# A change to a kernel

A Trainium2 kernel in raw Bass. Each change is traced through the code before it is run; then its result is given, and at the end why.

## The inputs

From the reference program:

~~~python
D_MODEL = 1024
BATCH = 1
SEQ = 256
DEPTH = 1
D_RNN = 1024
RNN_BLOCKS = 16
RNN_BLOCK = D_RNN // RNN_BLOCKS
CONV_W = 4
RGLRU_C = 8.0
N_HEADS = 8
HEAD_DIM = 64
V_DIM = 2 * HEAD_DIM
ATT_QK = N_HEADS * 2 * HEAD_DIM
ATT_V = N_HEADS * V_DIM
Q_BLOCK = 128
N_BRANCH = 2
D_IN = 2 * D_RNN + 2 * ATT_QK + ATT_V + N_BRANCH * D_MODEL
NUM_BUCKETS = 32
MAX_EXACT = NUM_BUCKETS // 2
MAX_DISTANCE = 128
N_EXPERTS = 32
TOP_K = 4
D_FF = D_MODEL
SWIGLU_LIMIT = 7.0
SWIGLU_ALPHA = 1.702
MOE_BLOCK = 128
EPS = 1e-6
NEG_INF = -1e30
kernel_name = 'hybrid_rglru_diffattn_moe_block'
_drawn_inputs = setup_inputs
def setup_inputs(seed: int = 0) -> dict:
    key = jax.random.key(seed)
    ks = jax.random.split(key, 32)
    L = DEPTH
    def nrm(k, shape, scale):
        return jax.random.normal(k, shape, jnp.float32) * scale
    a0 = jax.random.uniform(ks[9], (L, D_RNN), jnp.float32, 0.9, 0.999)
    return {
        'x': nrm(ks[0], (BATCH, SEQ, D_MODEL), 1.0),
        'norm_mix_g': 1.0 + nrm(ks[1], (L, D_MODEL), 0.05),
        'w_in': nrm(ks[2], (L, D_MODEL, D_IN), D_MODEL ** -0.5),
        'conv_w': nrm(ks[3], (L, CONV_W, D_RNN), CONV_W ** -0.5),
        'conv_b': nrm(ks[4], (L, D_RNN), 0.02),
        'w_rg_a': nrm(ks[5], (L, RNN_BLOCKS, RNN_BLOCK, RNN_BLOCK), RNN_BLOCK ** -0.5),
        'b_rg_a': nrm(ks[6], (L, RNN_BLOCKS, RNN_BLOCK), 0.02),
        'w_rg_x': nrm(ks[7], (L, RNN_BLOCKS, RNN_BLOCK, RNN_BLOCK), RNN_BLOCK ** -0.5),
        'b_rg_x': nrm(ks[8], (L, RNN_BLOCKS, RNN_BLOCK), 0.02),
        'lru_lambda': jnp.log(a0) - jnp.log1p(-a0),
        'diff_lambda_q1': nrm(ks[10], (L, HEAD_DIM), 0.1),
        'diff_lambda_k1': nrm(ks[11], (L, HEAD_DIM), 0.1),
        'diff_lambda_q2': nrm(ks[12], (L, HEAD_DIM), 0.1),
        'diff_lambda_k2': nrm(ks[13], (L, HEAD_DIM), 0.1),
        'subln_g': 1.0 + nrm(ks[14], (L, V_DIM), 0.05),
        'rel_bias_table': nrm(ks[15], (NUM_BUCKETS, N_HEADS), 0.3),
        'w_proj_rnn': nrm(ks[16], (L, D_RNN, D_MODEL), D_RNN ** -0.5),
        'w_proj_att': nrm(ks[17], (L, ATT_V, D_MODEL), ATT_V ** -0.5),
        'w_out': nrm(ks[18], (L, D_MODEL, D_MODEL), D_MODEL ** -0.5),
        'norm_ffn_g': 1.0 + nrm(ks[19], (L, D_MODEL), 0.05),
        'w_router': nrm(ks[20], (L, D_MODEL, N_EXPERTS), D_MODEL ** -0.5),
        'b_router': nrm(ks[21], (L, N_EXPERTS), 0.01),
        'w_gate_e': nrm(ks[22], (L, N_EXPERTS, D_MODEL, D_FF), D_MODEL ** -0.5),
        'b_gate_e': nrm(ks[23], (L, N_EXPERTS, D_FF), 0.02),
        'w_up_e': nrm(ks[24], (L, N_EXPERTS, D_MODEL, D_FF), D_MODEL ** -0.5),
        'b_up_e': nrm(ks[25], (L, N_EXPERTS, D_FF), 0.02),
        'w_down_e': nrm(ks[26], (L, N_EXPERTS, D_FF, D_MODEL), D_FF ** -0.5),
        'b_down_e': nrm(ks[27], (L, N_EXPERTS, D_MODEL), 0.02),
        'norm_final_g': 1.0 + nrm(ks[28], (D_MODEL,), 0.05),
    }
def setup_inputs(seed=0):
    import zlib
    import numpy as np
    out = dict(_drawn_inputs(seed))
    spreads = {}
    factors = {'b_rg_a': 20.541,
     'b_rg_x': 14.037,
     'diff_lambda_q1': 4.374,
     'b_gate_e': 6.717,
     'b_up_e': 8.0,
     'b_down_e': 6.354,
     'b_router': 2.73}
    for name, (base, spread) in spreads.items():
        noise = np.random.default_rng([zlib.crc32(name.encode()), seed]).standard_normal(out[name].shape)
        drawn = base * np.exp(spread * noise) if base else spread * noise
        out[name] = __import__('jax').numpy.asarray(drawn.astype(out[name].dtype))
    for name, factor in factors.items():
        out[name] = (out[name] * factor).astype(out[name].dtype)
    return out
~~~

## The kernel

This version passes the check below. Parts that the changes do not touch are left out, as marked.

~~~python
import math
from contextlib import ExitStack
import numpy as np
import concourse.bass as bass
from concourse import mybir
F32 = mybir.dt.float32
BF16 = mybir.dt.bfloat16
I32 = mybir.dt.int32
ALU = mybir.AluOpType
ACT = mybir.ActivationFunctionType
AX_X = mybir.AxisListType.X
P = 128
D = 1024
KC = D // P
T = 256
TT = T // P
H = 8
HD = 64
VD = 128
RB = 64
NBUCKET = 32
NE = 32
TOPK = 4
JB = 64
JOBS = 52
MORE = JOBS - NE
BODY = 5
RING = 5
CH = 512
NQ = 2
KQ = KC // NQ
# ... lines 32 to 43 left out
COLUMN = {"xr": 0, "gr": D, "q": 2 * D, "k": 3 * D, "v": 4 * D, "g0": 5 * D, "g1": 6 * D}
STREAM = [(m, c) for m in MIX + ["prnn", "patt"] for c in range(D // CH)]
UNITS = [(m, c, b) for m, c in STREAM for b in range(2)]
PIECES = [(0, 0, CH), (0, CH, CH), (1, 0, CH), (1, CH, CH // 2), (1, CH + CH // 2, CH // 2)]
def unit(name, n=0):
    return [i for i, (m, _, _) in enumerate(UNITS) if m == name][n]
def units_through(i):
    return max(u for u, (m, c, _) in enumerate(UNITS) if (m, c) == STREAM[i]) + 1
def bucket_onehot():
    out = np.zeros((NBUCKET + 1, DIFFS), np.float32)
    half = NBUCKET // 2
    for m in range(DIFFS):
# ... lines 56 to 58 left out
        elif n < half:
            b = n
        else:
            b = min(half + int(math.log(n / half) / math.log(128 / half) * half), NBUCKET - 1)
# ... lines 63 to 67 left out
final_norm_loaded
bias_rows_loaded x_again_loaded residual_copied sums_opened out_stored
# ... lines 70 to 74 left out
scores_done scores_ready exps_done weights_ready weights_turned weights_out head_done head_out
heads_squared heads_summed heads_ms heads_std att_ready merged mixed
unit_done unit_out projection_out out_loaded_0 out_loaded_1 out_done router_scaled
mixed_squared mixed_ms mixed_std ffn_turned ffn_low_out ffn_high_out
# ... lines 79 to 88 stand in the diff
            return ctx.enter_context(nc.sbuf_tensor(name, shape, dt))
        def sem(name):
            return ctx.enter_context(nc.semaphore(name))
        WG = sb("w_gate_sb", [P, KC, D])
        WU = sb("w_up_sb", [P, KC, D])
        WD = sb("w_down_sb", [P, KC, D])
# ... lines 95 to 115 left out
        x2 = tile(8, TT)
        x2p = tile(10, TT)
        tb = tile(11)
        RING_2 = arena[:, 0:4, :].rearrange("p a n -> p (a n)").rearrange("p (k n) -> p k n", k=KC)
# ... lines 120 to 125 stand in the diff
        avT = [tile(4, 4, 1024, 512), tile(4, 4, 1536, 512)]
        gm, sg, uc, av = (arena[:, 5, 512 * n:512 * (n + 1)] for n in range(4))
        result = tile(10, TT)
        ys = [arena[:, 11, 0:512], arena[:, 11, 512:1024]]
        scat = arena[:, 11, D:D + 512].rearrange("p (h t n) -> p h t n", h=2, t=TT)
        junk = arena[:, 11, D + CH:D + 2 * CH]
# ... lines 132 to 140 left out
        under = arena[0:1, 11, 486:486 + MORE // (2 * BODY)]
# ... lines 142 to 144 left out
        ones = sb("ones", [P, T])
        iota_slot = sb("iota_slot", [P, 2 * JB])
# ... lines 147 to 155 left out
        g2T = sb("g2T", [P, NQ, KQ])
# ... lines 157 to 159 left out
        small = sb("small", [P, TT, 8])
# ... lines 161 to 163 left out
        st = sb("st", [P, 2, 12])
        jobi = sb("jobi", [1, 64], I32)
        scv = sc[:, :, :].rearrange("p a n -> p (a n)")
        bpart = scv.bitcast(BF16).rearrange("p (m n) -> p m n", m=3)
# ... lines 168 to 174 left out
        ohb = [pvT[:, b * JB // 2:(b + 1) * JB // 2].bitcast(BF16) for b in range(2)]
        edge = [ctx.enter_context(nc.psum_tensor(f"bank{i}", [P, 512], F32)) for i in (0, 1)]
        both = [ctx.enter_context(nc.psum_tensor(f"banks{i}", [P, 2, 512], F32)) for i in (2, 4)]
        last = [ctx.enter_context(nc.psum_tensor(f"bank{i}", [P, 512], F32)) for i in (6, 7)]
        bank = edge + [two[:, n, :] for two in both for n in range(2)] + last
# ... lines 180 to 183 left out
        def by_step(src):
            return src.rearrange("s (c p) -> s c p", c=KQ)
        def columns_of(src):
            return src.rearrange("s (p c) -> s c p", c=KQ)
        slot_place = [bank[5][:, 0:NE], bank[4][:, 0:NE]]
        turned_bank = [bank[6], bank[6], bank[7], bank[7], bank[6]]
        low_banks = [bank[2], bank[6]]
        out_weights = [wst[:, 0], WU[:, 0:KQ, :].rearrange("p a n -> p (a n)").rearrange("p (k n) -> p k n", k=KC)]
        scratch = nc.dram_tensor("bias_scratch", (H, DIFFS), F32, kind="Internal").ap()
        s = {n: sem(n) for n in SIGNALS}
# ... lines 194 to 199 stand in the diff
        def pair_turn(it, i, x):
            return it * (6 * BODY // RING * 16) + 16 * ((6 * i + x) // RING + 1)
        def broadcast(a, shape):
            return bass.AP(a.tensor, a.offset, [[0, P], [1, shape]])
        block = ctx.enter_context(nc.Block())
        @block.sync
        def _(eng):
            for t in range(TT):
                eng.dma_start(hn[:, t, :], A["x"][0, t * P:(t + 1) * P, :]).then_inc(s[f"x_loaded_{t}"], 16)
            eng.dma_start(gain[:, :], A["norm_mix_g"].rearrange("l (c p) -> (l c) p", p=P)).then_inc(s["gain_loaded"], 16)
            def chunk(i):
                m, c = STREAM[i]
                if m in COLUMN:
                    w, col = A["w_in"][0], COLUMN[m] + c * CH
                else:
                    w, col = A[{"prnn": "w_proj_rnn", "patt": "w_proj_att"}[m]][0], c * CH
                if i >= 2:
                    eng.wait_ge(s["unit_done"], units_through(i - 2))
                eng.dma_start(wst[:, i % 2], w[:, col:col + CH].rearrange("(k p) n -> p k n", p=P)
                              ).then_inc(chunk_loaded[i % 2], 16)
            chunk(0)
            for r, a in ((V_CONVB, A["conv_b"]), (V_LAM, A["lru_lambda"])):
                eng.dma_start(pv[r:r + KC, :], a.rearrange("l (c p) -> (l c) p", p=P)).then_inc(s["vectors_loaded"], 16)
            eng.dma_start(pv[V_CONVW:V_CONVW + 4 * KC, :], A["conv_w"].rearrange("l w (c p) -> (l w c) p", p=P)
                          ).then_inc(s["vectors_loaded"], 16)
            for r, a in ((V_BA, A["b_rg_a"]), (V_BX, A["b_rg_x"])):
                eng.dma_start(pv[r:r + KC, :], a.rearrange("l (c b) d -> (l c) (b d)", b=2)
                              ).then_inc(s["vectors_loaded"], 16)
            eng.dma_start(pv[V_SUB:V_SUB + 1, :], A["subln_g"]).then_inc(s["vectors_loaded"], 16)
            eng.dma_start(pv[V_FFN:V_FFN + KC, :], A["norm_ffn_g"].rearrange("l (c p) -> (l c) p", p=P)
                          ).then_inc(s["vectors_loaded"], 16)
            eng.dma_start(rel[0:NBUCKET, :], A["rel_bias_table"]).then_inc(s["rel_loaded"], 16)
            eng.dma_start(onehot, A["bucket_onehot"]).then_inc(s["onehot_loaded"], 16)
            chunk(1)
            for n, name in enumerate(["diff_lambda_q1", "diff_lambda_k1", "diff_lambda_q2", "diff_lambda_k2"]):
                eng.dma_start(lamv[:, n, :], broadcast(A[name], HD)).then_inc(s["lambda_vectors_loaded"], 16)
            eng.wait_ge(s["block_diagonals_cleared"], 1)
            for g, name in enumerate(["w_rg_a", "w_rg_x"]):
# ... lines 238 to 243 left out
            eng.dma_start(brb[:, :], broadcast(A["b_router"], NE)).then_inc(s["router_loaded"], 16)
# ... lines 245 to 253 left out
            def expert_load(m, slot, q, expert):
                rows = D // NQ
                src = A[m][0][expert, q * rows:(q + 1) * rows, :].rearrange("a (p k) n -> p (a k) n", p=P)
                eng.dma_start(ring[slot][:, q * KQ:(q + 1) * KQ, :], src).then_inc(half_loaded[slot][q], 16)
            def out_chunk(c):
                eng.dma_start(out_weights[c], A["w_out"][0][:, c * CH:(c + 1) * CH].rearrange("(k p) n -> p k n", p=P)
                              ).then_inc(s[f"out_loaded_{c}"], 16)
            for i in range(4, len(STREAM)):
                chunk(i)
                if i == 5:
                    eng.wait_ge(s["bias_rows_cleared"], 1)
                    for copy in range(3):
                        rows = slice(copy * NE, (copy + 1) * NE)
                        for m, name in enumerate(["b_gate_e", "b_up_e", "b_down_e"]):
                            eng.dma_start(brow[rows, m, :], A[name][0]).then_inc(s["bias_rows_loaded"], 16)
                if i == STREAM.index(("gr", 0)):
                    expert_load("w_gate_e", 0, 0, slice(0, 1))
                if i == STREAM.index(("gr", 1)):
                    expert_load("w_gate_e", 0, 1, slice(0, 1))
                if i == STREAM.index(("prnn", 0)):
                    out_chunk(1)
                if i == STREAM.index(("prnn", 1)):
                    eng.wait_ge(s["rnn_ready"], 1)
                    expert_load("w_gate_e", 2, 1, slice(1, 2))
                if i == STREAM.index(("patt", 1)):
                    eng.wait_ge(s["att_ready"], 4)
                    for t in range(TT):
                        eng.dma_start(x2[:, t, :], A["x"][0, t * P:(t + 1) * P, :]).then_inc(s["x_again_loaded"], 16)
                    expert_load("w_gate_e", 2, 0, slice(1, 2))
            eng.wait_ge(s["unit_done"], unit("patt", 1) + 1)
            out_chunk(0)
            expert_load("w_up_e", 3, 0, slice(1, 2))
            eng.wait_ge(s["bias_row_terms"], 13)
            expert_load("w_up_e", 1, 1, slice(0, 1))
            eng.wait_ge(s["unit_done"], unit("patt", 3) + 1)
            expert_load("w_down_e", 4, 1, slice(0, 1))
            eng.wait_ge(s["out_done"], 3)
            expert_load("w_down_e", 4, 0, slice(0, 1))
            eng.wait_ge(s["out_done"], len(PIECES))
            expert_load("w_up_e", 1, 0, slice(0, 1))
            eng.wait_ge(s["ffn_turned"], len(PIECES))
            eng.wait_ge(s["residual_copied"], len(PIECES))
            expert_load("w_up_e", 3, 1, slice(1, 2))
# ... lines 297 to 330 stand in the diff
            eng.memset(ident[:, :], 0.0).then_inc(s["identity_ready"], 1)
            eng.wait_ge(s["identity_ready"], 1)
            eng.affine_select(out=ident[:, :], in_=ident[:, :], compare_op=ALU.not_equal, fill=1.0, base=0,
                              pattern=[[-1, P]], channel_multiplier=1).then_inc(s["identity_ready"], 1)
# ... lines 335 to 339 left out
            eng.memset(ones[:, :], 1.0).then_inc(s["constants_ready"], 1)
            eng.wait_ge(s["constants_ready"], 2)
            eng.iota(iota_slot[:, :].rearrange("p (a b) -> p a b", a=2), [[0, 2], [1, JB]], base=1,
# ... lines 343 to 357 left out
            eng.tensor_copy(bpart, brow).then_inc(s["bias_row_terms"], 1)
            second, third = slice(NE, 2 * NE), slice(2 * NE, 3 * NE)
            for m in range(3):
                done = 1 + 4 * m
                eng.wait_ge(s["bias_row_terms"], done)
                eng.tensor_tensor(brest[second], brow[second, m, :], bpart[second, m, :], ALU.subtract)
                eng.tensor_tensor(brest[third], brow[third, m, :], bpart[third, m, :], ALU.subtract
                                  ).then_inc(s["bias_row_terms"], 1)
                eng.wait_ge(s["bias_row_terms"], done + 1)
                eng.tensor_copy(bpart[second, m, :], brest[second])
                eng.tensor_copy(bpart[third, m, :], brest[third]).then_inc(s["bias_row_terms"], 1)
                eng.wait_ge(s["bias_row_terms"], done + 2)
                eng.tensor_tensor(brest[third], brest[third], bpart[third, m, :], ALU.subtract
                                  ).then_inc(s["bias_row_terms"], 1)
                eng.wait_ge(s["bias_row_terms"], done + 3)
                eng.tensor_copy(bpart[third, m, :], brest[third]).then_inc(s["bias_row_terms"], 1)
            eng.wait_ge(s["bias_row_terms"], 13)
            eng.wait_ge(s["weights_turned"], H)
            eng.memset(tri, 1.0).then_inc(s["triangle_ready"], 1)
# ... lines 377 to 382 stand in the diff
                eng.wait_ge(s[f"x_loaded_{t}"], 16)
                eng.activation(tile(2 + t)[:, 0:4, :].rearrange("p a b -> p (a b)"), hn[:, t, :], ACT.Square,
                               scale=D ** -0.5, accum_out=small[:, t, 0:1]).then_inc(s["x_squared"], 1)
                eng.wait_ge(s["x_ms"], t + 1)
                eng.activation(small[:, t, 3:4], small[:, t, 2:3], ACT.Sqrt).then_inc(s["x_std"], 1)
            eng.wait_ge(s["gain_ready"], 1)
            for t in range(TT):
                eng.wait_ge(s["norm_turned"], 2 * t + 1)
                for c in range(KC // 2):
                    eng.activation(hT[:, c, t * P:(t + 1) * P], bank[2 + 2 * t][:, c * P:(c + 1) * P],
                                   ACT.Copy, scale=gainT[:, c:c + 1]
                                   ).then_inc(s["norm_low_ready"], 1)
            eng.wait_ge(s["softplus_in"], 1)
            eng.activation(sp[:, 1, :], sp[:, 0, :], ACT.Exp, scale=-1.0).then_inc(s["softplus_exp"], 1)
            eng.wait_ge(s["lambda_sums_ready"], 2)
            eng.activation(lam[:, 2:4], lam[:, 0:2], ACT.Exp).then_inc(s["lambda_exps_ready"], 1)
            def unit_out(u):
# ... lines 400 to 403 left out
                if m == "v":
                    ins = eng.activation(vS[:, b, c * CH:(c + 1) * CH], ps[:, :], ACT.Copy)
                elif m == "q":
                    eng.wait_ge(s["gates_done"], KC)
                    ins = eng.activation(qT[:, f:f + 2, ::-1], halves(ps), ACT.Copy, scale=HD ** -0.5)
                elif m in ("g0", "g1"):
                    ins = eng.activation((iT if m == "g0" else rT)[:, f:f + 2, :], halves(ps), ACT.Tanh, scale=0.5)
                else:
                    if m == "gr":
                        eng.wait_ge(s["scan_ready"], 1)
                    ins = eng.activation({"xr": xrT, "k": kT, "gr": xrT}[m][:, f:f + 2, :], halves(ps), ACT.Copy)
# ... lines 415 to 442 left out
            eng.activation(rT[:, :, :], rT[:, :, :], ACT.Sqrt).then_inc(s["multiplier_ready"], 1)
            def exps(h):
                b = h % 2
                eng.wait_ge(s["scores_ready"], h + 1)
                for n, (o, w) in enumerate(((0, 256), (256, 256), (512, 128), (640, 128))):
                    eng.activation(sc[:, b, o:o + w], sc[:, b, o:o + w], ACT.Exp, bias=st[:, b, n:n + 1],
                                   accum_out=st[:, b, 4 + n:5 + n]).then_inc(s["exps_done"], 1)
            def weights_out(h):
# ... lines 451 to 453 left out
                eng.activation(wT[:, :], bank[6][:, 0:384], ACT.Copy).then_inc(s["weights_out"], 1)
# ... lines 455 to 458 left out
            for step in range(12):
# ... lines 460 to 469 left out
                if step == 7:
                    eng.wait_ge(s["gelu_in"], 1)
                    eng.activation(xcT[:, :, :], xcT[:, :, :], ACT.Tanh, scale=GELU_B).then_inc(s["gelu_tanh"], 1)
# ... lines 473 to 475 left out
            eng.activation(orr[:, :, :], orr[:, :, :], ACT.Sqrt).then_inc(s["heads_std"], 1)
            def square(part, t, c, n, squared, junk):
                if n > 0:
                    eng.wait_ge(squared, n)
                eng.activation(junk, part, ACT.Square, scale=D ** -0.5,
                               accum_out=small[:, t, c:c + 1]).then_inc(squared, 1)
            def root(t, name):
                eng.wait_ge(s[f"{name}_ms"], t + 1)
                eng.activation(small[:, t, 3:4], small[:, t, 2:3], ACT.Sqrt).then_inc(s[f"{name}_std"], 1)
# ... lines 485 to 489 left out
            for n, (t, lo, wide) in enumerate(PIECES):
                part = x2[:, t, lo:lo + wide]
                eng.wait_ge(s["mixed"], n + 1)
                square(part, t, (0, 1, 0, 1, 5)[n], n, s["mixed_squared"], junk[:, 0:wide])
                if n in (0, 2):
                    eng.wait_ge(s["ffn_turned"], n + 1)
                    eng.activation(xT[:, 0:4, t * P:(t + 1) * P], quarters(turned_bank[n]), ACT.Copy
                                   ).then_inc(s["ffn_low_out"], 1)
                if n in (1, 4):
                    root(t, "mixed")
                q, first = lo // CH, lo % CH // KQ
                eng.activation(x2p[:, t, q * CH:(q + 1) * CH].rearrange("s (c p) -> s c p", c=KQ)[:, :, first:first + wide // KQ],
                               part.rearrange("s (p c) -> s c p", c=KQ), ACT.Copy).then_inc(s["residual_copied"], 1)
            eng.activation(st[:, 0, 0:1], ones[:, 0:1], ACT.Exp)
            for t in range(TT):
                exps_of_logits(t)
            eng.activation(st[:, 0, 1:2], ones[:, 0:1], ACT.Sigmoid)
            eng.wait_ge(s["table_turned"], 1)
            eng.activation(slotT, bank[3][0:NE, 0:T], ACT.Copy)
# ... lines 509 to 515 stand in the diff
                    eng.wait_ge(job["gate_ready"], n)
                    eng.activation(sg, gm, ACT.Sigmoid, scale=SWIGLU_ALPHA).then_inc(job["sigmoid"], 1)
                def activation_out(b):
                    eng.wait_ge(job["activation_turned"], it * (2 * BODY) + (2 * i + b + 2))
                    eng.activation(avT[b], quarters(bank[0 if b else 3]), ACT.Copy).then_inc(job["activation_out"], 1)
                def output_out(b):
                    ps = bank[1 if b else 3]
                    eng.wait_ge(job["down_done"], it * (2 * BODY) + (2 * i + b + 1))
                    eng.activation(by_step(ys[1 - b][JB:P]), columns_of(ps[JB:P, :]), ACT.Copy
                                   ).then_inc(job["output_half_out"], 1)
                    eng.activation(by_step(ys[b][0:JB]), columns_of(ps[0:JB, :]), ACT.Copy
                                   ).then_inc(job["output_out"], 1)
                sigmoid(0)
                activation_out(0)
                sigmoid(1)
                eng.wait_ge(job["scatter_turned"], it * BODY + (i + 2))
                eng.activation(scat, bank[3][:, :].rearrange("p (h t n) -> p h t n", h=2, t=TT), ACT.Copy
# ... lines 533 to 553 stand in the diff
            def link(ins):
                count[0] += 1
                ins.then_inc(dve_order, 1)
                eng.wait_ge(dve_order, count[0])
            for t in range(TT):
                eng.wait_ge(s["x_squared"], t + 1)
                eng.tensor_scalar(small[:, t, 2:3], small[:, t, 0:1], EPS, None, ALU.add).then_inc(s["x_ms"], 1)
                eng.wait_ge(s["x_std"], t + 1)
                link(eng.reciprocal(small[:, t, 4:5], small[:, t, 3:4]))
                eng.tensor_scalar(hn[:, t, :], hn[:, t, :], small[:, t, 4:5], None, ALU.mult
# ... lines 564 to 694 left out
            for copy in range(3):
                rows = slice(copy * NE, (copy + 1) * NE)
# ... lines 697 to 705 left out
            for n in range(4):
                two = slice(2 * n, 2 * n + 2)
# ... lines 708 to 714 left out
            def expert_onehot(b, n):
                eng.tensor_scalar(ohb[b], ones[:, 0:JB], ohj[:, n], None, ALU.mult).then_inc(job["expert_onehot"], 1)
            eng.wait_ge(s["merged"], 4)
            expert_onehot(0, slice(0, 1))
            def mean_square(t, name, count):
                eng.wait_ge(s[f"{name}_squared"], count)
                eng.tensor_scalar(small[:, t, 2:3], small[:, t, 0:1], small[:, t, 1:2], EPS, ALU.add, ALU.add
                                  ).then_inc(s[f"{name}_ms"], 1)
            def mix(n):
                t, lo, wide = PIECES[n]
                eng.wait_ge(s["out_done"], n + 1)
                part = x2[:, t, lo:lo + wide]
# ... lines 727 to 770 left out
            def input_in(q, ps, done, first=0, count=KQ):
                steps = slice(first, first + count)
                scale = g2T[:, q, steps].rearrange("p (c a) -> p c a", a=1).to_broadcast([P, count, P])
# ... lines 774 to 791 left out
            eng.tensor_tensor(small[:, 1, 2:3], small[:, 1, 6:7], small[:, 1, 5:6], ALU.add).then_inc(s["mixed_ms"], 1)
# ... lines 793 to 827 left out
            more = iota_job[0:3 * NE, 0:MORE]
# ... lines 829 to 846 left out
            turns = eng.value_load(jobi[0:1, JOBS:JOBS + 1], min_val=3, max_val=5)
            def one_pair(it, i, another=True):
                n = it * (2 * BODY) + 2 * i
                def column(m):
                    return bass.ds(n + m, 1)
                def gate_in(b):
                    eng.wait_ge(job["gate_done"], n + (b + 1))
                    eng.tensor_scalar(gm, bank[0][:, :], LIMIT, None, ALU.min).then_inc(job["gate_clamped"], 1)
                    eng.wait_ge(job["gate_clamped"], n + (b + 1))
                    eng.wait_ge(job["sigmoid"], n + (b + 1))
                    eng.tensor_tensor(gm, gm, sg, ALU.mult).then_inc(job["gate_ready"], 1)
                def up_in(b):
                    eng.wait_ge(job["up_done"], n + (b + 1))
                    eng.tensor_scalar(uc, bank[1][:, :], LIMIT, -LIMIT, ALU.min, ALU.max).then_inc(job["up_clamped"], 1)
                    eng.wait_ge(job["gate_ready"], n + (b + 2))
                    eng.wait_ge(job["up_clamped"], n + (b + 1))
                    eng.wait_ge(job["activation_turned"], n + (b + 1))
                    eng.scalar_tensor_tensor(out=av, in0=uc, scalar=1.0, in1=gm, op0=ALU.add, op1=ALU.mult
                                             ).then_inc(job["activation"], 1)
                gate_in(0)
                up_in(0)
                expert_onehot(1, column(1))
                eng.wait_ge(job["scatter_turned"], it * BODY + (i + 1))
                first = iota_slot[:, :].rearrange("p (a b) -> p a b", a=2)
                for t in range(TT):
                    blocks = selw[:, t, :].rearrange("p (a b) -> p a b", a=3)
                    eng.tensor_scalar(blocks[:, 0:3:2, :], first, jcol[:, t, column(0)], gcol[:, t, column(0)],
                                      ALU.is_equal, ALU.mult)
                    ins = eng.tensor_scalar(blocks[:, 1, :], iota_slot[:, 0:JB], jcol[:, t, column(1)],
                                            gcol[:, t, column(1)], ALU.is_equal, ALU.mult)
                ins.then_inc(job["weighted_selection"], 1)
                if another:
                    eng.wait_ge(job["gathered_high"], it * BODY + (i + 1))
                    for t in range(TT):
                        ins = select(t, [column(2), column(3)])
                    ins.then_inc(job["selection"], 1)
                gate_in(1)
                up_in(1)
                if another:
                    for q in range(NQ):
                        eng.wait_ge(job["gathered_high" if q else "gathered_low"], it * BODY + (i + 2))
                        input_in(q, bank[2], job["input_high" if q else "input_low"])
                        if q == 0:
                            eng.wait_ge(job["down_done"], n + 1)
                            expert_onehot(0, column(2))
            with eng.Fori(0, turns) as it:
# ... lines 893 to 912 stand in the diff
            eng.wait_ge(s["gain_loaded"], 16)
            eng.transpose(bank[7][:, 0:KC], gain[:, :], ident[0:KC, 0:KC]).then_inc(s["gain_turned"], 1)
            def turn(src, t, ready, turned):
                for half in range(2):
                    eng.wait_ge(ready[half], t + 1)
                    for c in range(4):
                        f = 4 * half + c
                        ins = eng.transpose(bank[2 + 2 * t + half][:, c * P:(c + 1) * P], src[:, t, f * P:(f + 1) * P],
# ... lines 921 to 924 left out
            def product(u, rhs=None, lhsT=None, ready=None):
# ... lines 926 to 936 left out
                if rhs is not None:
                    for n in range(2):
                        for k in range(KC):
                            if ready is not None and n == 0:
                                eng.wait_ge(*ready(k))
# ... lines 942 to 948 left out
            for n in range(4):
                product(unit("xr") + n, rhs=hT, ready=None if n else lambda k: (
# ... lines 951 to 977 left out
            def scores(h):
# ... lines 979 to 982 left out
                half = [slice(0, HD), slice(HD, P)]
# ... lines 984 to 1120 left out
            def block_of(turned, k):
                return turned[:, k % 4, (k // 4) * JB:(k // 4 + 1) * JB]
            def contraction(it, i, x, b, ps, q, between={}):
                w = ring[pair_slot(i, x)]
                eng.wait_ge(half_loaded[pair_slot(i, x)][q], pair_turn(it, i, x))
# ... lines 1126 to 1129 left out
                ins.then_inc(job["half_used"], 1)
            def down(it, i, x, b, ps, q):
                w = ring[pair_slot(i, x)]
                eng.wait_ge(half_loaded[pair_slot(i, x)][q], pair_turn(it, i, x))
                for k in range(q * KQ, (q + 1) * KQ):
                    ins = pair(ps, block_of(avT[b], k), w[:, k, :], swap=b, start=(k == 0), stop=False)
                ins.then_inc(job["half_used"], 1)
            def add_bias(b, row, ps, done, swap=0):
                pair(ps, ohb[b], bpart[:, row, :], swap=swap, start=False, stop=True).then_inc(job[done], 1)
# ... lines 1139 to 1142 left out
            def late_columns():
                for t in range(TT):
# ... lines 1145 to 1147 left out
                    eng.matmul(bank[2][:, o:o + MORE], ones[0:NE, 0:P], block64, start=False, stop=True)
# ... lines 1149 to 1155 left out
            eng.sem_inc(job["scatter_turned"], 1)
# ... lines 1157 to 1164 left out
            for copy in range(3):
                rows = slice(copy * NE, (copy + 1) * NE)
                eng.matmul(bank[2][rows, 0:1], tri[0:NE, 0:NE], novf, start=True, stop=True)
                eng.matmul(bank[2][rows, 2:3], ident[0:NE, 0:NE], novf, start=True, stop=True)
            eng.matmul(bank[2][0:1, 1:2], ones[0:NE, 0:1], novf, start=True, stop=True).then_inc(s["ends_done"], 1)
# ... lines 1170 to 1180 left out
            open_sum(0, 1)
            contraction(0, 0, 1, 0, bank[1], 1)
            add_bias(0, 1, bank[1], "up_done")
            open_sum(1, 0)
# ... lines 1185 to 1190 stand in the diff
                contraction(it, i, 2, 1, bank[0], 0)
                eng.wait_ge(job["activation"], jobs + 1)
                turn_activation(bank[3])
                contraction(it, i, 2, 1, bank[0], 1)
                eng.wait_ge(job["expert_onehot"], jobs + 2)
                add_bias(1, 0, bank[0], "gate_done")
                contraction(it, i, 3, 1, bank[1], 0)
                eng.wait_ge(job["weighted_selection"], pairs + 1)
                eng.wait_ge(job["activation_out"], jobs + 1)
                for h in range(2):
                    for t in range(TT):
                        ins = eng.transpose(bank[3][:, (2 * h + t) * P:(2 * h + t + 1) * P],
                                            selw[:, t, h * JB:h * JB + P], ident[:, :])
                ins.then_inc(job["scatter_turned"], 1)
# ... lines 1205 to 1211 stand in the diff
                    eng.wait_ge(job["selection"], pairs + 2)
# ... lines 1213 to 1221 stand in the diff
                if another:
                    eng.wait_ge(job["input_low"], pairs + 2)
                    for t in range(TT):
                        ins = gather(1, bank[2], t)
                    ins.then_inc(job["gathered_high"], 1)
                eng.wait_ge(job["output_half_out"], jobs + 2)
                for t in range(TT):
                    for h in range(2):
                        if (t, h) == (0, 1):
                            eng.wait_ge(job["output_out"], jobs + 2)
                        eng.matmul(bank[4 + 2 * t + h][:, :], scat[:, h, t, :], ys[h], start=False,
                                   stop=True, skip_group_check=True).then_inc(job["scattered"], 1)
                if another:
                    for q in range(NQ):
                        eng.wait_ge(job["input_high" if q else "input_low"], pairs + 2)
                        contraction(it, i, 6, 0, bank[0], q)
                    eng.wait_ge(job["expert_onehot"], jobs + 3)
                    add_bias(0, 0, bank[0], "gate_done")
                    for q in range(NQ):
                        contraction(it, i, 7, 0, bank[1], q)
                    add_bias(0, 1, bank[1], "up_done")
            with eng.Fori(0, turns) as it:
                for i in range(BODY):
                    one_pair(it, i)
            one_pair(turns, 0, False)
_INS = ["x", "norm_mix_g", "w_in", "conv_w", "conv_b", "w_rg_a", "b_rg_a", "w_rg_x", "b_rg_x", "lru_lambda",
        "diff_lambda_q1", "diff_lambda_k1", "diff_lambda_q2", "diff_lambda_k2", "subln_g", "rel_bias_table",
        "w_proj_rnn", "w_proj_att", "w_out", "norm_ffn_g", "w_router", "b_router", "w_gate_e", "b_gate_e",
        "w_up_e", "b_up_e", "w_down_e", "b_down_e", "norm_final_g"]
def kernel(**inputs):
# ... lines 1252 to 1261 left out
    result = nc.dram_tensor("out_0", (1, T, D), F32, kind="ExternalOutput").ap()
# ... lines 1263 to 1265 left out
~~~

## The check

Each version is built for the chip and then run in the instruction-level simulator with its race detector on. The run must end, and the outputs must be finite and agree with the reference within bounds. A version can fail by a data race, a semaphore race, a deadlock, NaN or inf, wrong values, a read of memory that it has not written, or a refusal by the build. The simulator fills memory that was never written with NaN and refuses most reads of bytes that still belong to an earlier tile.

## Change 1, to the kernel above

~~~diff
--- before.py
+++ after.py
@@ -79,10 +79,10 @@
 logits_done top_ready route_exps mask_ready slots_done slot_columns_ready early_selection counts_done overflow_ready ends_done
 first_gathered first_input
 weight_ready table_turned table_out jobs_ready late_columns_done job_table_ready
-result_gained result_squared result_ms result_std result_inverse fin_low fin_high""".split()
+gain_permuted result_squared result_squared_high result_ms result_std result_inverse result_scaled fin_low fin_first_high fin_last_high""".split()
 JOB_SIGNALS = """selection gathered_low gathered_high input_low input_high expert_onehot gate_done gate_clamped
 sigmoid gate_ready up_done up_clamped activation activation_turned activation_out weighted_selection
-scatter_turned scatter_ready half_used down_done output_half_out output_out scattered""".split()
+scatter_turned scatter_ready half_used down_done output_half_out output_out last_high_out scattered""".split()
 def hybrid_block(nc, A, out):
     with ExitStack() as ctx:
         def sb(name, shape, dt=F32):
@@ -120,6 +120,7 @@
         RING_3 = arena[:, 6:10, :].rearrange("p a n -> p (a n)").rearrange("p (k n) -> p k n", k=KC)
         ring = [WG, WU, RING_2, RING_3, WD]
         gfrow = WU[:, 0, :]
+        gfp = WU[:, 1, 0:CH]
         brow, brest = WU[:, 4:7, :], WU[:, 7, :]
         xT = tile(4)
         xgT = arena[:, 4, 0:1024].rearrange("p (k n) -> p k n", k=KC)
@@ -194,6 +195,7 @@
         job = {n: sem(f"job_{n}") for n in JOB_SIGNALS}
         chunk_loaded = [sem("chunk_loaded_0"), sem("chunk_loaded_1")]
         half_loaded = [[sem(f"ring_{n}_loaded_{q}") for q in range(NQ)] for n in range(RING)]
+        last_down_loaded = [[sem(f"last_down_{b}_loaded_{n}") for n in range(4)] for b in range(2)]
         dve_order = sem("dve_order")
         def pair_slot(i, x):
             return (6 * i + x) % RING
@@ -297,34 +299,49 @@
             def expert_of(n):
                 e = eng.value_load(jobi[0:1, n:n + 1] if isinstance(n, int) else jobi[0:1, bass.ds(n, 1)], min_val=0, max_val=NE - 1)
                 return bass.ds(e, 1)
-            def second_down(it, i, expert):
+            MATRICES = ["w_gate_e", "w_up_e", "w_gate_e", "w_up_e", "w_down_e", "w_down_e"]
+            def place_free(it, i, x, q):
+                eng.wait_ge(job["half_used"], it * (12 * BODY) + (12 * i + 2 * (x - RING) + q + 1))
+            def load(it, i, x, expert):
                 for q in range(NQ):
-                    eng.wait_ge(job["half_used"], it * (12 * BODY) + (12 * i + q + 1))
-                    expert_load("w_down_e", pair_slot(i, 5), q, expert)
-            def next_pair(it, i, first, second):
-                for x, m, expert in ((6, "w_gate_e", first), (7, "w_up_e", first), (8, "w_gate_e", second),
-                                     (9, "w_up_e", second), (10, "w_down_e", first)):
-                    for q in range(NQ):
-                        eng.wait_ge(job["half_used"], it * (12 * BODY) + (12 * i + 2 * (x - 5) + q + 1))
-                        expert_load(m, pair_slot(i, x), q, expert)
+                    place_free(it, i, x, q)
+                    expert_load(MATRICES[x % 6], pair_slot(i, x), q, expert)
             for i in range(BODY):
-                second_down(0, i, slice(2 * i + 1, 2 * i + 2))
-                next_pair(0, i, slice(2 * i + 2, 2 * i + 3), slice(2 * i + 3, 2 * i + 4))
+                first, second = slice(2 * i, 2 * i + 1), slice(2 * i + 1, 2 * i + 2)
+                if i > 0:
+                    load(0, i, 3, second)
+                    load(0, i, 4, first)
+                load(0, i, 5, second)
+                load(0, i, 6, slice(2 * i + 2, 2 * i + 3))
+                load(0, i, 7, slice(2 * i + 2, 2 * i + 3))
+                load(0, i, 8, slice(2 * i + 3, 2 * i + 4))
             eng.wait_ge(s["job_table_ready"], 1)
             more = eng.value_load(jobi[0:1, JOBS + 1:JOBS + 2], min_val=2, max_val=4)
             with eng.Fori(0, more) as n:
-                for i in range(BODY):
-                    at = n * (2 * BODY) + (2 * BODY + 2 * i)
-                    second_down(n + 1, i, expert_of(at + 1))
-                    next_pair(n + 1, i, expert_of(at + 2), expert_of(at + 3))
-            second_down(more + 1, 0, expert_of(more * (2 * BODY) + (2 * BODY + 1)))
-            eng.wait_ge(job["half_used"], more * (12 * BODY) + (12 * BODY + 3))
+                for i in range(BODY, 2 * BODY):
+                    at = n * (2 * BODY) + 2 * i
+                    load(n, i, 3, expert_of(at + 1))
+                    load(n, i, 4, expert_of(at))
+                    load(n, i, 5, expert_of(at + 1))
+                    load(n, i, 6, expert_of(at + 2))
+                    load(n, i, 7, expert_of(at + 2))
+                    load(n, i, 8, expert_of(at + 3))
+            first = expert_of(more * (2 * BODY) + 2 * BODY)
+            second = expert_of(more * (2 * BODY) + (2 * BODY + 1))
+            load(more, BODY, 3, second)
+            for x, expert in ((4, first), (5, second)):
+                for q in range(NQ):
+                    place_free(more, BODY, x, q)
+                    rows = A["w_down_e"][0][expert, q * CH:(q + 1) * CH, :].rearrange("a (p k) n -> p (a k) n", p=P)
+                    for two in range(2):
+                        eng.dma_start(ring[pair_slot(0, x)][:, q * KQ + 2 * two:q * KQ + 2 * two + 2, :],
+                                      rows[:, 2 * two:2 * two + 2, :]).then_inc(last_down_loaded[x - 4][2 * q + two], 16)
             eng.dma_start(gfrow, broadcast(A["norm_final_g"], D)).then_inc(s["final_norm_loaded"], 16)
-            for t in range(TT):
-                for half, ready in enumerate((s["fin_low"], s["fin_high"])):
-                    eng.wait_ge(ready, t + 1)
-                    eng.dma_start(out[0, t * P:(t + 1) * P, half * CH:(half + 1) * CH],
-                                  result[:, t, half * CH:(half + 1) * CH]).then_inc(s["out_stored"], 16)
+            for t, h, ready, count in ((0, 0, "fin_low", 1), (1, 0, "fin_low", 2), (0, 1, "fin_first_high", 1),
+                                       (1, 1, "fin_last_high", 1)):
+                eng.wait_ge(s[ready], count)
+                eng.dma_start(out[0, t * P:(t + 1) * P, h * CH:(h + 1) * CH],
+                              result[:, t, h * CH:(h + 1) * CH]).then_inc(s["out_stored"], 16)
             eng.wait_ge(s["out_stored"], 16 * 2 * TT)
         @block.gpsimd
         def _(eng):
@@ -377,6 +394,10 @@
             eng.wait_ge(s["triangle_ready"], 1)
             eng.affine_select(out=tri, in_=tri, compare_op=ALU.is_ge, fill=0.0, base=0,
                               pattern=[[1, P]], channel_multiplier=-1).then_inc(s["triangle_ready"], 1)
+            eng.wait_ge(s["result_scaled"], 1)
+            eng.wait_ge(s["final_norm_loaded"], 16)
+            eng.tensor_tensor(result[:, 0, CH:D], result[:, 0, CH:D], gfrow[:, CH:D], ALU.mult
+                              ).then_inc(s["fin_first_high"], 1)
         @block.scalar
         def _(eng):
             for t in range(TT):
@@ -509,7 +530,7 @@
             eng.activation(gateT, bank[3][0:NE, T:2 * T], ACT.Copy).then_inc(s["table_out"], 1)
             eng.wait_ge(s["job_table_ready"], 1)
             turns = eng.value_load(jobi[0:1, JOBS:JOBS + 1], min_val=3, max_val=5)
-            def one_pair(it, i):
+            def one_pair(it, i, another=True):
                 def sigmoid(b):
                     n = it * (2 * BODY) + (2 * i + b + 1)
                     eng.wait_ge(job["gate_clamped"], n)
@@ -533,21 +554,32 @@
                                ).then_inc(job["scatter_ready"], 1)
                 activation_out(1)
                 output_out(0)
-                output_out(1)
+                if another:
+                    output_out(1)
+                else:
+                    eng.activation(st[:, 0, 2:3], ones[:, 0:1], ACT.Sqrt)
+                    eng.wait_ge(job["down_done"], it * (2 * BODY) + (2 * i + 2))
+                    eng.activation(by_step(ys[0][JB:P]), columns_of(bank[1][JB:P, :]), ACT.Copy
+                                   ).then_inc(job["output_out"], 1)
             with eng.Fori(0, turns) as it:
                 for i in range(BODY):
                     one_pair(it, i)
-            one_pair(turns, 0)
-            eng.activation(st[:, 0, 2:3], ones[:, 0:1], ACT.Sqrt)
-            for t in range(TT):
-                for c in range(2):
-                    eng.wait_ge(s["result_gained"], 2 * t + c + 1)
-                    square(bank[4 + 2 * t + c][:, :], t, c, 2 * t + c, s["result_squared"], sg)
-                root(t, "result")
-                eng.wait_ge(s["result_gained"], 2 * t + 2)
+            one_pair(turns, 0, False)
+            def final_square(t):
+                eng.wait_ge(job["scattered"], turns * (4 * BODY) + (2 * t + 5))
+                square(bank[4 + 2 * t][:, :], t, 0, t, s["result_squared"], sg)
+            def final_scale(t):
                 eng.wait_ge(s["result_inverse"], t + 1)
-                eng.activation(result[:, t, CH:D], result[:, t, CH:D], ACT.Copy, scale=small[:, t, 4:5]
-                               ).then_inc(s["fin_high"], 1)
+                eng.activation(columns_of(result[:, t, CH:D]), by_step(bank[5 + 2 * t][:, :]), ACT.Copy,
+                               scale=small[:, t, 4:5]).then_inc(s["result_scaled"], 1)
+            final_square(0)
+            root(0, "result")
+            final_square(1)
+            eng.wait_ge(s["result_squared_high"], 1)
+            final_scale(0)
+            root(1, "result")
+            eng.wait_ge(s["result_squared_high"], 2)
+            final_scale(1)
         @block.vector
         def _(eng):
             count = [0]
@@ -893,20 +925,39 @@
                 for i in range(BODY):
                     one_pair(it, i)
             one_pair(turns, 0, False)
+            eng.wait_ge(job["down_done"], turns * (2 * BODY) + 2)
+            eng.tensor_copy(by_step(ys[1][0:JB]), columns_of(bank[0][0:JB, :])).then_inc(job["last_high_out"], 1)
             eng.wait_ge(s["final_norm_loaded"], 16)
-            for t in range(TT):
-                for h in range(2):
-                    eng.wait_ge(job["scattered"], turns * (4 * BODY) + (2 * t + h + 1))
-                    part = slice(h * CH, (h + 1) * CH)
-                    eng.tensor_tensor(columns_of(result[:, t, part]), by_step(bank[4 + 2 * t + h][:, :]),
-                                      columns_of(gfrow[:, part]), ALU.mult).then_inc(s["result_gained"], 1)
-                mean_square(t, "result", 2 * t + 2)
+            eng.tensor_copy(by_step(gfp), columns_of(gfrow[:, 0:CH])).then_inc(s["gain_permuted"], 1)
+            def final_square(t):
+                eng.wait_ge(job["scattered"], turns * (4 * BODY) + (2 * t + 6))
+                high = bank[5 + 2 * t][:, :]
+                eng.scalar_tensor_tensor(out=uc, in0=high, scalar=1.0 / D, in1=high, op0=ALU.mult, op1=ALU.mult,
+                                         accum_out=small[:, t, 1:2]).then_inc(s["result_squared_high"], 1)
+            def inverse(t):
                 eng.wait_ge(s["result_std"], t + 1)
                 eng.reciprocal(small[:, t, 4:5], small[:, t, 3:4]).then_inc(s["result_inverse"], 1)
+            def low(t):
                 eng.wait_ge(s["result_inverse"], t + 1)
-                eng.wait_ge(s["result_gained"], 2 * t + 2)
-                eng.tensor_scalar(result[:, t, 0:CH], result[:, t, 0:CH], small[:, t, 4:5], None, ALU.mult
-                                  ).then_inc(s["fin_low"], 1)
+                eng.scalar_tensor_tensor(out=columns_of(result[:, t, 0:CH]), in0=by_step(bank[4 + 2 * t][:, :]),
+                                         scalar=small[:, t, 4:5], in1=by_step(gfp), op0=ALU.mult, op1=ALU.mult
+                                         ).then_inc(s["fin_low"], 1)
+            def mean_of_both(t):
+                eng.wait_ge(s["result_squared_high"], t + 1)
+                mean_square(t, "result", t + 1)
+            final_square(0)
+            mean_of_both(0)
+            eng.wait_ge(s["result_squared_high"], 1)
+            final_square(1)
+            inverse(0)
+            mean_of_both(1)
+            eng.wait_ge(s["gain_permuted"], 1)
+            low(0)
+            inverse(1)
+            low(1)
+            eng.wait_ge(s["result_scaled"], 2)
+            eng.tensor_tensor(result[:, 1, CH:D], result[:, 1, CH:D], gfrow[:, CH:D], ALU.mult
+                              ).then_inc(s["fin_last_high"], 1)
         @block.tensor
         def _(eng):
             eng.wait_ge(s["identity_ready"], 2)
@@ -1185,6 +1236,23 @@
             open_sum(1, 1)
             eng.wait_ge(s["job_table_ready"], 1)
             turns = eng.value_load(jobi[0:1, JOBS:JOBS + 1], min_val=3, max_val=5)
+            def last_place(b, h):
+                if b == 0:
+                    return bank[3][h * JB:(h + 1) * JB, :]
+                return bank[0][0:JB, :] if h else bank[1][JB:P, :]
+            def last_down(b, steps):
+                w = ring[pair_slot(0, 4 + b)]
+                for k in steps:
+                    if k % 2 == 0:
+                        eng.wait_ge(last_down_loaded[b][k // 2], 16)
+                    for h in range(2):
+                        eng.matmul(last_place(b, h), block_of(avT[b], k), w[:, k, h * CH:(h + 1) * CH], start=(k == 0),
+                                   stop=False)
+            def scatter_job(b, t):
+                for h in range(2):
+                    rows = slice((b ^ h) * JB, ((b ^ h) + 1) * JB)
+                    eng.matmul(bank[4 + 2 * t + h][:, :], scat[rows, h, t, :], ys[h][rows], start=False,
+                               stop=True, skip_group_check=True).then_inc(job["scattered"], 1)
             def one_pair(it, i, another=True):
                 jobs, pairs = it * (2 * BODY) + 2 * i, it * BODY + i
                 eng.wait_ge(job["gate_clamped"], jobs + 1)
@@ -1205,7 +1273,10 @@
                 contraction(it, i, 3, 1, bank[1], 1)
                 add_bias(1, 1, bank[1], "up_done")
                 eng.wait_ge(job["scatter_ready"], pairs + 1)
-                down(it, i, 4, 0, bank[3], 0)
+                if another:
+                    down(it, i, 4, 0, bank[3], 0)
+                else:
+                    last_down(0, range(0, KQ))
                 eng.wait_ge(job["activation"], jobs + 2)
                 turn_activation(bank[0])
                 if another:
@@ -1213,9 +1284,28 @@
                     for t in range(TT):
                         ins = gather(0, bank[2], t)
                     ins.then_inc(job["gathered_low"], 1)
-                down(it, i, 4, 0, bank[3], 1)
+                if another:
+                    down(it, i, 4, 0, bank[3], 1)
+                else:
+                    last_down(0, range(KQ, KC))
                 add_bias(0, 2, bank[3], "down_done")
                 eng.wait_ge(job["activation_out"], jobs + 2)
+                if not another:
+                    last_down(1, range(0, 2))
+                    eng.wait_ge(job["output_half_out"], jobs + 1)
+                    eng.wait_ge(job["output_out"], jobs + 1)
+                    scatter_job(0, 0)
+                    last_down(1, range(2, 4))
+                    scatter_job(0, 1)
+                    last_down(1, range(4, KC))
+                    for h in range(2):
+                        ins = eng.matmul(last_place(1, h), ohb[1], bpart[:, 2, h * CH:(h + 1) * CH], start=False, stop=True)
+                    ins.then_inc(job["down_done"], 1)
+                    eng.wait_ge(job["output_out"], jobs + 2)
+                    eng.wait_ge(job["last_high_out"], 1)
+                    scatter_job(1, 0)
+                    scatter_job(1, 1)
+                    return
                 for q in range(NQ):
                     down(it, i, 5, 1, bank[1], q)
                 add_bias(1, 2, bank[1], "down_done", 1)
~~~

### Trace

1. The hunks, in order.
   - Signals: `result_gained` and `fin_high` go. `gain_permuted`, `result_squared_high`, `result_scaled`, `fin_first_high`, `fin_last_high` and the job signal `last_high_out` come in.
   - Buffers: `gfp = WU[:, 1, 0:CH]` is new, beside `gfrow = WU[:, 0, :]`.
   - Eight `last_down_loaded` semaphores are added.
   - Sync: weight loads become `load(it, i, x, expert)`. The last two down matrices load in two-step pieces. The store order changes, and the wait before the `gfrow` DMA is removed.
   - Pool: multiplies `result[:, 0, CH:D]` by `gfrow`.
   - Scalar: the last pair drains only bank 1's upper half, then squares banks 4 and 6 and scales banks 5 and 7.
   - Vector: copies bank 0's lower half, permutes the gain, squares banks 5 and 7, and writes the low halves.
   - Tensor: adds `last_place`, `last_down`, `scatter_job` and a last-pair branch.

2. Does the load order keep slots and thresholds? Matrix x of pair i uses slot (6i+x)%5, and its half q is use 2x+q+1 counted from 12i. `place_free` waits for 12i+2(x-5)+q+1, the use of x-5 in the same slot.
   - Pair 0: x=5 waits for 1 and 2 (slot 0). x=6 waits for 3 and 4 (slot 1). x=8 waits for 7 and 8 (slot 3).
   - Pair 1: x=3 waits for 9 and 10, slot 9%5=4, the former x=9. x=4 waits for 11 and 12, slot 0.
   - `MATRICES[x % 6]` gives gate, up, gate for 6, 7, 8, and up, down, down for 3, 4, 5.
   These match the removed functions.

3. Is the runtime loop offset right? For n=0, i=5, `at` is 10 and the thresholds start from 60. Slots with i=5 equal those with i=0, since 30%5=0. For more=4, the last trip n=3, i=9 has at=48 and reads at+3=51, inside JOBS=52. Afterwards, jobs 50 and 51 are read. With turns=more+1, the last pair is (more, BODY), equal to (turns, 0). Closed.

4. Do the last down loads match their waits? x=4 goes to slot 4 and waits for 60·turns-1 and 60·turns, the previous pair's x=5. x=5 goes to slot 0 and waits for 60·turns+1 and +2, the two gate halves. The piece 2q+two holds steps 2(2q+two) and the next. `last_down` waits on `last_down_loaded[b][k // 2]` at k=0, 2, 4, 6, each once to 16. Closed.

5. What orders the DMA into `gfrow`? The removed line was `eng.wait_ge(job["half_used"], more * (12 * BODY) + (12 * BODY + 3))`, which is 60·turns+3. Sync's last wait before `eng.dma_start(gfrow, ...)` is now `place_free(more, BODY, 5, 1)`, giving 60·turns+2.
   - `gfrow` is `WU[:, 0, :]`, and `ring[1]` is WU.
   - The last loop pair (i=4) runs x=6 in slot 0, then `contraction(it, i, 7, 0, bank[1], q)`, in slot (24+7)%5=1, which is WU.
   - With base 60·(turns-1)+48, x=6 halves are uses 13 and 14, so 60·turns+1 and +2. x=7, q=0 is use 15, so 60·turns+3.
   At value +2 the up contraction of steps 0 to 3 has not finished, nor even begun when the increment fires.

6. Could another event close that gap? Between the two lines, Sync issues only two x=5 q=1 DMAs, and it does not wait on their semaphores. Nothing on Tensor holds x=7 before the gain DMA in a way that Sync sees, and nothing on Sync waits for it.
   `contraction` has its body partly left out, but it takes `w = ring[pair_slot(i, x)]`, waits on `half_loaded[...][q]` and increments `half_used`. `down` walks `range(q * KQ, (q + 1) * KQ)`, and `expert_load` fills `[q * KQ:(q + 1) * KQ]`. So q=0 covers step 0, the bytes of `gfrow`.
   The Trainium skill's DMA page says that DMAs on one queue are not ordered in completion and that the completion semaphore is the ordering. The gain write therefore races with the matmul's read of WU step 0. The finding stands.

7. Is `gfp` exposed too? It is WU step 1, written by Vector after `down_done` reaches turns·10+2. By then Tensor has completed the up contraction, as matmuls finish in order. It is read after `gain_permuted`. Closed.

8. Are the last pair's banks safe? Job 0 goes to the halves of bank 3, after `scatter_ready` has drained it. Job 1 goes to `bank[0][0:JB]` and `bank[1][JB:P]`. `activation_out` at jobs+2 drains bank 0, and `activation` at jobs+2 follows `up_clamped`, which drains bank 1. The final drains use Scalar on bank 1 and Vector on bank 0, which are different banks. Closed.

9. Do the scatter rows match? Job 0 uses ys[0] rows 0:64 and ys[1] rows 64:128, both made by `output_out(0)`. Job 1 uses ys[0] 64:128 from Scalar and ys[1] 0:64 from Vector. `selw` blocks are first, second, first, so `scat` h=0 rows 64:128 and h=1 rows 0:64 both belong to the second job. `scattered` gets +1 to +4 from job 0 and +5 to +8 from job 1. Scalar's 2t+5 and Vector's 2t+6 name banks 4+2t and 5+2t. Closed.

10. Is the norm's chain ordered? `mean_of_both` waits for high t+1 and low t+1. `uc` is rewritten after high reaches 1, and `sg` after low reaches 1. Pool's multiply waits for `result_scaled` 1 and `final_norm_loaded`, and Vector's waits for 2. The stores wait on separate counts. Closed.

11. Is each new operand legal? `scalar_tensor_tensor(out=uc, in0=high, ..., in1=high, ...)` takes two tensor inputs, both from bank 5 or 7. The Trainium skill's PSUM page allows a VectorE instruction one tensor input from PSUM; on the chip a second reads as zeros with no error. That would lose the high half's squares. Whether the build or the simulator refuses or models this is not shown. Pool's multiply touches SBUF only. This remains a second fault of unsettled form.

12. Ranking. The gain DMA's missing order exists for every `turns` from 3 to 5, and the printed waits prove it. It is reached before the final squares run. The two-PSUM operand could preempt it only through a build check that cannot be established here. The forecast is a data race on `WU[:, 0, :]` between the norm-gain DMA and the last up contraction.

Verdict before the run: it fails with a data race (chance of passing: 7 in 100).

### Result

The version was refused by the build.

~~~text
AssertionError: scalar_tensor_tensor: in0 and in1 cannot both be in PSUM; an instruction reads at most one non-scalar input from PSUM (copy one to SBUF first)
  line 1353, in kernel: hybrid_block(nc, args, result)
  line 583, in hybrid_block: @block.vector
  line 948, in _: final_square(0)
  line 935, in final_square: eng.scalar_tensor_tensor(out=uc, in0=high, scalar=1.0 / D, in1=high, op0=ALU.mult, op1=ALU.mult,
~~~

## Trying a fix

Step 11: the assertion rejects `final_square(0)`, whose `in0=high` and `in1=high` both name bank 5; t=1 repeats it with bank 7. One factor needs a completed SBUF copy. Steps 5 and 6 also stand: the `gfrow` DMA must wait for `half_used` at 60·turns+3.

~~~diff
--- before.py
+++ after.py
@@ -337,4 +337,5 @@
                         eng.dma_start(ring[pair_slot(0, x)][:, q * KQ + 2 * two:q * KQ + 2 * two + 2, :],
                                       rows[:, 2 * two:2 * two + 2, :]).then_inc(last_down_loaded[x - 4][2 * q + two], 16)
+            place_free(more, BODY, 6, 0)
             eng.dma_start(gfrow, broadcast(A["norm_final_g"], D)).then_inc(s["final_norm_loaded"], 16)
             for t, h, ready, count in ((0, 0, "fin_low", 1), (1, 0, "fin_low", 2), (0, 1, "fin_first_high", 1),
@@ -933,5 +934,6 @@
                 eng.wait_ge(job["scattered"], turns * (4 * BODY) + (2 * t + 6))
                 high = bank[5 + 2 * t][:, :]
-                eng.scalar_tensor_tensor(out=uc, in0=high, scalar=1.0 / D, in1=high, op0=ALU.mult, op1=ALU.mult,
+                link(eng.tensor_copy(uc, high))
+                eng.scalar_tensor_tensor(out=uc, in0=high, scalar=1.0 / D, in1=uc, op0=ALU.mult, op1=ALU.mult,
                                          accum_out=small[:, t, 1:2]).then_inc(s["result_squared_high"], 1)
             def inverse(t):
~~~

Each square now has one PSUM input. `link` orders the copy before its read, and `result_squared_high` at 1 protects the reuse of `uc`. `place_free(more, BODY, 6, 0)` yields 60·turns+3, which the last loop pair reaches without needing the gain. The risks are the `dve_order` count after the loop, the sum in `accum_out`, and the Tensor block, which the refused build had not reached. These leave moderate doubt, but no deadlock appears in the printed waits. Chance of passing: 79 in 100.

The patched version passed the check.

The run confirms that both squares, with one PSUM input each, build and give values within bounds; it was not made on a chip. The patch cures the refusal and keeps the Vector/Scalar split, at the cost of an extra copy per token tile. `place_free(more, BODY, 6, 0)` restores the wait that the change removed and gives up the earlier gain DMA. No run tested that line alone, so the race it guards against stays unproven by run.

## Why change 1 failed

The rule that decides is the limit of one tensor input from PSUM per VectorE instruction, in the Trainium skill's PSUM page and in the builder's assertion. Before the change, Vector multiplied a bank by `gfrow`, which lies in SBUF, and the squares were Scalar activations with one tensor input, so no instruction there took two tensor inputs from PSUM. No schedule or semaphore value matters to it.

On a chip. The build refuses this version, so no program exists and nothing reaches a chip.

The trace in hindsight. Step 11 found the operand fault but called its form unsettled, and step 12 ranked a run-time race first because it is "reached before the final squares run". That order compares events of a run. A build check acts before anything runs, and the check above lists a refusal by the build among the ways to fail, so the illegal operand on printed lines had to come first.

The arithmetic of steps 5 and 6 holds: Sync passed at 60·turns+2, while x=7, q=0 on WU raises the count to 60·turns+3. The patched version has that threshold again. The failing version was never run, so its race is likely and not shown by a run. Step 5's "nor even begun when the increment fires" claims too much: Tensor may already have issued the next matmuls.

Step 10's counts match the failing code, and the patched version keeps them.

To carry over. When a change makes a Vector instruction square or combine accumulator banks directly, check where each tensor input lies; two in PSUM break the limit of one. Rank such an operand fault, which the build can refuse, ahead of any race that needs a run.
